# A change to a kernel

A Trainium2 kernel in raw Bass. Each change is traced through the code before it is run; then its result is given, and at the end why.

## The inputs

From the reference program:

~~~python
D_MODEL = 1024
BATCH = 1
SEQ = 256
DEPTH = 2
N_MIXERS = 2
N_META = 16
GDN_HEADS = 8
GDN_HEAD_DIM = 128
GDN_WIDTH = GDN_HEADS * GDN_HEAD_DIM
GDN_CONV = 4
CHUNK = 64
META_PAD = (-N_META) % CHUNK
SC_WIDTH = D_MODEL
SC_CONV = 3
D_FF = 2816
FFN_CONV = 3
N_LAYERS_A = (DEPTH + 1) // 2
N_LAYERS_B = DEPTH // 2
ALPHA = (2.0 * DEPTH) ** 0.25
BETA_INIT = (8.0 * DEPTH) ** -0.25
LN_EPS = 1e-5
RMS_EPS = 1e-6
L2_EPS = 1e-6
DEPTH_2 = 1
FOURIER_GROUPS = 4
FOURIER_WIDTH = D_MODEL // 2
FOURIER_GROUP_DIM = FOURIER_WIDTH // FOURIER_GROUPS
MLA_HEADS = 8
QK_NOPE_DIM = 64
QK_ROPE_DIM = 32
V_HEAD_DIM = (D_MODEL // 2) // MLA_HEADS
Q_LORA_RANK = 384
KV_LORA_RANK = 256
Q_BLOCK = 128
ROPE_THETA = 10000.0
NORM_EPS = 1e-6
N_ADA = 9
W_IN_COLS = FOURIER_WIDTH + Q_LORA_RANK + KV_LORA_RANK + QK_ROPE_DIM + 2 * D_MODEL
SPLIT_1 = FOURIER_WIDTH
SPLIT_2 = SPLIT_1 + Q_LORA_RANK
SPLIT_3 = SPLIT_2 + KV_LORA_RANK
SPLIT_4 = SPLIT_3 + QK_ROPE_DIM
_drawn_inputs = setup_inputs
def setup_inputs(seed=0):
    out = dict(first_inputs(seed))
    for name, value in second_inputs(seed + 1).items():
        if name != "x":
            out[name + "_2"] = value
    return out
def setup_inputs(seed=0):
    import zlib
    import numpy as np
    out = dict(_drawn_inputs(seed))
    spreads = {}
    factors = {'a_norm': 8.0,
     'ada_b_2': 4.644,
     'ffn1_norm_2': 8.0,
     'mix_norm_2': 8.0,
     'q_norm_2': 8.0,
     'w_q_up_2': 8.0,
     'kv_norm_2': 8.0,
     'w_kv_up_2': 4.573,
     'w_mla_out_2': 4.599,
     'ffn2_norm_2': 64.0,
     'final_norm_2': 8.847}
    for name, (base, spread) in spreads.items():
        noise = np.random.default_rng([zlib.crc32(name.encode()), seed]).standard_normal(out[name].shape)
        drawn = base * np.exp(spread * noise) if base else spread * noise
        out[name] = __import__('jax').numpy.asarray(drawn.astype(out[name].dtype))
    for name, factor in factors.items():
        out[name] = (out[name] * factor).astype(out[name].dtype)
    return out
~~~

## The kernel

This version passes the check below. Parts that the changes do not touch are left out, as marked.

~~~python
from contextlib import ExitStack
import numpy as np
import concourse.bass as bass
from concourse import mybir
F32 = mybir.dt.float32
F32R = mybir.dt.float32r
I32 = mybir.dt.int32
ALU = mybir.AluOpType
ACT = mybir.ActivationFunctionType
AX = mybir.AxisListType
P = 128
D = 1024
# ... lines 13 to 18 left out
HEADS = 8
NBLK = 2 * HEADS + 1
MB = NBLK - 1
GROUPS = [(0, 4), (4, 4), (8, 4), (12, 4), (16, 1)]
ALPHA = (2.0 * 2) ** 0.25
LN_EPS, RMS_EPS, L2_EPS, NORM_EPS = 1e-5, 1e-6, 1e-6, 1e-6
SM_SCALE = 96 ** -0.5
# ... lines 26 to 31 stand in the diff
]
OPENS_AT = {g: i for i, (l, g) in enumerate(s for s in STEPS if s[0] == 0)}
MERGE_AT = {m: i for i, m in enumerate(s for s in STEPS if s[0] > 0)}
WIDE_GATES = 4
# ... lines 36 to 41 stand in the diff
LATE_SPLITS = {16: 0, 18: 1, 21: 2}
def step_at(j):
    return STEPS[j] if 0 <= j < len(STEPS) else (None, None)
def turns_of(j):
    late = [step_at(j - 3)] if step_at(j - 3)[0] else []
    first = [step_at(j - 2)] if step_at(j - 2)[0] == 0 else []
    return [(l, g) for l, g in late + first if (l + 1, g) in MERGE_AT]
TURNS = [m for j in range(len(STEPS) + 3) for m in turns_of(j)]
TURN_AT = {m: i for i, m in enumerate(TURNS)}
# ... lines 51 to 55 left out
SLOTS = 4
SLOT_BLOCKS = FT // 2
U_V, U_Z = 2 * KT, 3 * KT
# ... lines 59 to 61 left out
def plan():
# ... lines 63 to 68 left out
    ]:
        out.append(Phase(name, first, units, blocks))
# ... lines 71 to 88 left out
LN_PHASES = ("a_out", "down0", "b_out", "down1")
RAW_TILES = {"a_out": 3, "down0": 2, "b_out": 3, "down1": 2}
SHIFT_TILES = 2
LO_AT = {2: 0, 8: KT}
SHIFT_A = 96
# ... lines 94 to 100 stand in the diff
    global _at
    _at += n
    return _at - n
V_ACONV = _place(24 * 4)
V_FCONV = _place(2 * FT * 3)
# ... lines 106 to 118 left out
def build(nc, io):
    ctx = ExitStack()
    with ctx:
        sem = lambda name: ctx.enter_context(nc.semaphore(name))
# ... lines 123 to 126 left out
        def new(name, shape, dt=F32):
# ... lines 128 to 151 left out
        cm = new("cm", [P, N_CONST, P])
# ... lines 153 to 161 left out
        gt = new("gt", [P, NBLK, P])
        bn = new("bn", [P, NBLK, P])
        ex_at = spot[0]
        ex = new("ex", [P, NBLK, P])
        ca = new("ca", [P, NBLK, P])
        gu = new("gu", [P, NBLK, P])
        st = new("st", [P, HEADS, P])
        assert spot[0] <= ring_at
        sqs = at("sqs", [P, 2 * NBLK, P], F32, ex_at)
        ktm = at("ktm", [P, NBLK, P], F32, xb_at)
        ot = gt
        rr = at("rr", [P, HEADS, P], F32, ring_at)
        vn = at("vn", [P, HEADS, P], F32, ring_at + HEADS * P * 4)
# ... lines 175 to 208 left out
        ps = [ctx.enter_context(nc.psum_tensor(f"ps{i}", [P, 512], F32)) for i in range(8)]
        raw_loaded = [sem(f"raw_loaded{s}") for s in range(SLOTS)]
        hi_split = sem("hi_split")
        lo_split = sem("lo_split")
        unit_done = sem("unit_done")
        tiles_read = sem("tiles_read")
        ld_x, ld_small, ld_cm, ld_ada = sem("ld_x"), sem("ld_small"), sem("ld_cm"), [sem("ld_ada0"), sem("ld_ada1")]
        ld_c = sem("ld_c")
        ada_done = sem("ada_done")
        rhs_hi, rhs_ready = sem("rhs_hi"), sem("rhs_ready")
        a_tap, a_conv, a_act = sem("a_tap"), sem("a_conv"), sem("a_act")
        f_tap, f_conv, f_gate, hid_hi, hid_ready = sem("f_tap"), sem("f_conv"), sem("f_gate"), sem("hid_hi"), sem("hid_ready")
        mean_mm, xc_ready, sq_ready, var_mm, y_ready, hf_ready = (sem(n) for n in ("mean_mm", "xc_ready", "sq_ready", "var_mm", "y_ready", "hf_ready"))
        sum_ready, guess_ready, eps_ready = sem("sum_ready"), sem("guess_ready"), sem("eps_ready")
        dve_step, act_step = sem("dve_step"), sem("act_step")
        out_done = sem("out_done")
        sums = sb[:, 1, :]
        v_ready, sq_sum, rest_col, rest_row, rstd_col, rstd_row = (sem(n) for n in ("v_ready", "sq_sum", "rest_col", "rest_row", "rstd_col", "rstd_row"))
        ident = cm[:, C_IDENT, :]
        ones = cm[:, C_ONES, :]
        def v1(i):
            return vec[:, i:i + 1] if isinstance(i, int) else vec[:, bass.ds(i, 1)]
# ... lines 231 to 237 stand in the diff
        four1, pf_ready, four2, f_hi, f_ready = (sem(n) for n in ("four1", "pf_ready", "four2", "f_hi", "f_ready"))
        q_mm, q_read, k_mm, k_read, v_mm, v_read = (sem(n) for n in ("q_mm", "q_read", "k_mm", "k_read", "v_mm", "v_read"))
        rope_ready, s_mm, m_ready2, p_exp, p_ready, t_mm, t_read, o_mm, o_hi, o_ready, gates_ready, lat_v, lat_guess, late_g, late_u = (sem(n) for n in ("rope_ready", "s_mm", "m_ready2", "p_exp", "p_ready", "t_mm", "t_read", "o_mm", "o_hi", "o_ready", "gates_ready", "lat_v", "lat_guess", "late_g", "late_u"))
        ld_dft, ang_ready, cs_ready, y_hi, y_lo = (sem(n) for n in ("ld_dft", "ang_ready", "cs_ready", "y_hi", "y_lo"))
        c_ready, b_tap, lo_added = sem("c_ready"), sem("b_tap"), sem("lo_added")
# ... lines 243 to 247 left out
        def sc(at_, n):
            return small[:, at_:at_ + n]
        def groups_of(n):
            return 2 if n == SEQ else 3
        def group(n, j):
            o = j * P if (j + 1) * P <= n else n - P
            return slice(o, o + P)
        def first_of(bank, g):
            return ps[bank][:, 0:g * P].rearrange("p (g n) -> p g n", n=P)[:, :, 0]
# ... lines 257 to 263 left out
        def shifts(i):
            return small[:, 3 * KT * i:3 * KT * i + KT].unsqueeze(2).to_broadcast([P, KT, 2])
# ... lines 266 to 268 left out
            return lambda m: small[:, 3 * KT * i + m:3 * KT * i + m + 1]
        def blocks_at(kind, b0, n):
            at_ = kind * MB * P + b0 * P
            return kvq[:, at_:at_ + n * P] if b0 < MB else kvqm[:, kind * P:(kind + 1) * P]
        def gate_places(g):
# ... lines 274 to 281 stand in the diff
            if not blocks:
                return
            act.wait_ge(raw_loaded[s], t * 16 + 16)
            if not isinstance(t, int) or t:
                act.wait_ge(unit_done, t * SLOTS + (s + 1 - SLOTS))
            nc.scalar.activation(whi[:, s, 0:blocks * P], raw[:, s, 0:blocks * P], ACT.Copy).then_inc(hi_split, 1)
# ... lines 288 to 293 left out
        def steps(eng, phase, body, done=0):
            t0, n = phase.first // SLOTS, phase.units // SLOTS
            after = BLOCKS_AFTER.get(phase.name, 0)
            whole = n if after == phase.blocks else n - 1
            with eng.Fori(done, whole) as i:
                body(i + t0, i, phase.blocks)
# ... lines 300 to 306 stand in the diff
            def __call__(self, instruction):
                instruction.then_inc(self.s, 1)
                self.n += 1
                return self.n
# ... lines 311 to 314 left out
        def _(sp):
# ... lines 316 to 325 left out
            for p in PHASES:
                t0, n = p.first // SLOTS, p.units // SLOTS
                begin = 0
                if p.first == 0:
                    load(p, 0, 0)
                    sp.dma_start(cm[:], io["cm"]).then_inc(ld_cm, 16)
# ... lines 332 to 339 left out
        def _(pool):
            for g, i in OPENS_AT.items():
                b0, n = GROUPS[g]
                pool.wait_ge(mm_cb, i + 1)
# ... lines 344 to 349 stand in the diff
            for o in range(2):
                pool.dma_start(ring[:, o, :], io["ada_w"][o]).then_inc(ld_ada[o], 16)
            with pool.Fori(1, ADA_OPS // 2) as i:
                for o in range(2):
# ... lines 354 to 358 left out
        def _(act):
            mine = Steps(act, act_step)
            def rhs_round(version, k, src, n):
                nc.scalar.activation(hhi[:, k, 0:n], src, ACT.Copy).then_inc(rhs_hi, 1)
# ... lines 363 to 408 left out
            nc.scalar.activation(sqs_flat[:, 2 * MB * P:2 * NBLK * P], kvqm[:, 0:2 * P], ACT.Square).then_inc(sq_gdn, 1)
            def a_v(u):
                s = u % SLOTS
                act.wait_ge(unit_done, u + 1)
                nc.scalar.activation(tb[:, s % 2, :], ps[s][:, 0:TOK], ACT.Copy, scale=col(u * 4 + (V_ACONV + 3))).then_inc(a_tap, 1)
            def a_next_hi(u):
                split_hi(act, u // SLOTS + 1, u % SLOTS, KT)
            for u in range(U_V, U_Z - 1):
# ... lines 417 to 420 left out
            a_v(U_Z - 1)
            def turned(m):
                l, g = m
                b0, n = GROUPS[g]
                i = TURN_AT[m]
# ... lines 426 to 432 stand in the diff
                nc.scalar.activation(ex[:, b0:b0 + n, :], ex[:, b0:b0 + n, :], ACT.Exp).then_inc(d_exp, 1)
                nc.scalar.activation(gt[:, b0:b0 + n, :], ps[4][:, 0:n * P].rearrange("p (b t) -> p b t", t=P), ACT.Exp).then_inc(d_exp, 1)
            def turned_rows(f):
                kind, g = ROWS[f]
                b0, n = GROUPS[g]
                act.wait_ge(mm_tr, f + 1)
                for j in range(n):
                    b = b0 + j
                    last = nc.scalar.activation(blocks_at(2, b, 1) if kind else ktm[:, b, :], ps[6][:, j * P:(j + 1) * P], ACT.Copy,
                                                scale=S_(2 if kind else 15)[:, b:b + 1])
                last.then_inc(tr_read, 1)
            def early_z(u):
                act.wait_ge(unit_done, u + 1)
                nc.scalar.activation(zs[:, u - U_Z, :], ps[u % SLOTS][:, TOK - N_A:TOK], ACT.Copy).then_inc(tiles_read, 1)
                a_next_hi(u)
            def late_silu():
                a_silu(U_Z - 1, 1)
                act.wait_ge(tiles_read, SLOTS + U_Z + EARLY_Z)
                nc.scalar.activation(zs[:, 0:EARLY_Z, :], zs[:, 0:EARLY_Z, :], ACT.Silu)
            def meta_values():
                act.wait_ge(mm_v0, 1)
                nc.scalar.activation(vn[:, 7, :], ps[4][:, 0:P], ACT.Copy).then_inc(v0_read, 1)
                for h in range(HEADS):
                    last = nc.scalar.activation(rr[:, h, :], ps[4][:, 0:P], ACT.Copy, scale=vec[:, V_HEAD + h:V_HEAD + h + 1])
                last.then_inc(vm_ready, 1)
# ... lines 458 to 470 stand in the diff
                        a_next_hi(U_Z - 1)
                    if j < EARLY_Z:
                        early_z(U_Z + j)
                if j == LATE_SILU:
                    late_silu()
                if j in ROWS_AT:
                    turned_rows(ROWS_AT[j])
# ... lines 478 to 483 left out
            def a_z(u):
                s = u % SLOTS
                act.wait_ge(unit_done, u + 1)
                nc.scalar.activation(zs[:, u - U_Z, :], ps[s][:, TOK - N_A:TOK], ACT.Silu).then_inc(tiles_read, 1)
                split_hi(act, u // SLOTS + 1, s, KT)
            for c in range(2):
                a_z(U_Z + 2 * c + EARLY_Z)
                for q in range(2):
                    act.wait_ge(mm_vn, 2 * c + q + 1)
                    nc.scalar.activation(vn[:, 4 * q:4 * q + 4, :], ps[6 + q][:, :], ACT.Copy).then_inc(vn_ready, 1)
                a_z(U_Z + 2 * c + EARLY_Z + 1)
                if c:
                    act.wait_ge(o_read, 3)
                    nc.scalar.activation(ex[:, MB, :], ot[:, MB, :], ACT.Square)
                    nc.scalar.activation(ex[:, 0:MB:2, :], ot[:, 0:MB:2, :], ACT.Square).then_inc(sq_gdn, 1)
                for q in range(2):
                    act.wait_ge(mm_o, 2 * c + q + 1)
                    nc.scalar.activation(ot[:, 8 * q + c:8 * q + 8:2, :],
                                         ps[6 + q][:, :].rearrange("p (b t) -> p b t", t=P), ACT.Copy).then_inc(o_read, 1)
            act.wait_ge(o_read, 5)
            nc.scalar.activation(ex[:, 1:MB:2, :], ot[:, 1:MB:2, :], ACT.Square).then_inc(sq_gdn, 1)
            a_z(U_Z + 7)
            for h in range(HEADS):
                act.wait_ge(og_ready, h + 1)
                nc.scalar.activation(hhi[:, h, 0:N_A], ogb[:, h, :], ACT.Copy).then_inc(rhs_hi, 1)
            def act_hidden(name, n, taps=None):
                def body(t, i, blocks):
                    for p in range(2):
# ... lines 512 to 514 left out
                        if taps is not None:
                            c = j + CONV_AT[name]
                            nc.scalar.activation(tb[:, p, 0:n], ps[s0][:, 0:n], ACT.Copy, scale=col(j * 3 + taps)).then_inc(f_tap, 1)
# ... lines 518 to 525 left out
                        nc.scalar.activation(ahi[:, j, 0:n], ab[:, p, 0:n], ACT.Copy).then_inc(hid_hi, 1)
# ... lines 527 to 589 left out
            def act_hidden_late(name, split_ahead=0):
                def body(t, i, blocks, split=0):
                    for p in range(2):
# ... lines 593 to 601 left out
                        nc.scalar.activation(ahi[:, j, 0:SEQ], ab[:, p, 0:SEQ], ACT.Copy).then_inc(hid_hi, 1)
# ... lines 603 to 624 left out
            def b_cx(t, i, blocks):
                for p in range(2):
                    act.wait_ge(unit_done, t * SLOTS + (2 * p + 1))
                    act.wait_ge(tiles_read, t * SLOTS + (2 * p + SLOTS))
                    nc.scalar.activation(tb[:, p, 0:N_F0], ps[2 * p][:, 0:N_F0], ACT.Copy).then_inc(f_tap, 1)
                    split_hi(act, t + 1, 2 * p, blocks)
                    split_hi(act, t + 1, 2 * p + 1, blocks)
            def b_gate(t, i, blocks):
                for s in range(SLOTS):
                    split_hi(act, t + 1, s, blocks)
                    act.wait_ge(tiles_read, t * SLOTS + (SLOTS + s + 1))
                    nc.scalar.activation(ahi[:, i * SLOTS + s, 0:N_B], ab[:, s % 2, 0:N_B], ACT.Copy).then_inc(hid_hi, 1)
# ... lines 637 to 658 left out
            for u in range(X_GA):
                act.wait_ge(unit_done, MIX.first + u + 1)
                b_ = ps[u % SLOTS]
                if u == 0:
                    nc.scalar.activation(krot[64:96, :], b_[64:96, 0:SEQ], ACT.Copy).then_inc(tiles_read, 1)
                elif u < X_UF:
                    nc.scalar.activation(lat[:, u - X_LAT, :], b_[:, 0:SEQ], ACT.Copy).then_inc(tiles_read, 1)
                    act.wait_ge(tiles_read, SLOTS + MIX.first + u + 1)
                    nc.scalar.activation(lsq[:, u - X_LAT, :], lat[:, u - X_LAT, :], ACT.Square).then_inc(ls_sq, 1)
                else:
                    nc.scalar.activation(uf[:, u - X_UF, :], b_[:, 0:SEQ], ACT.Copy).then_inc(tiles_read, 1)
# ... lines 670 to 673 left out
            for j in range(5):
                act.wait_ge(lat_y, j + 1)
                nc.scalar.activation(lhi[:, j, :], lat[:, j, :], ACT.Copy, scale=col(V_QN + j)).then_inc(lat_hi, 1)
# ... lines 677 to 683 left out
            for j in range(4):
# ... lines 685 to 688 left out
                nc.scalar.activation(qt[0:96, 2 * j:2 * j + 2, :], ps[4 + j][0:96, :].rearrange("p (g n) -> p g n", n=SEQ), ACT.Copy).then_inc(q_read, 1)
            mix_splits(X_K, 3)
            for j in range(2):
# ... lines 692 to 695 left out
                nc.scalar.activation(vt[:, j, :], ps[4 + j][:, :], ACT.Copy).then_inc(v_read, 1)
# ... lines 697 to 699 left out
            for j in range(4):
                act.wait_ge(four1, j + 1)
                nc.scalar.activation(pf[:, j // 2, 2 * (j % 2):2 * (j % 2) + 2, :],
                                     ps[4 + j][:, :].rearrange("p (g n) -> p g n", n=SEQ), ACT.Copy).then_inc(pf_ready, 1)
            for u in range(X_GB + 2, X_GB + 4):
                gate_unit(u, u - X_GB + 4, ACT.Sigmoid)
            for g in range(4):
                act.wait_ge(four2, g + 1)
                nc.scalar.activation(fhi[:, g, :], ps[4 + g][:, 0:SEQ], ACT.Copy).then_inc(f_hi, 1)
            for u in range(X_GB + 4, X_GC):
                gate_unit(u, u - X_GB + 4, ACT.Sigmoid)
            for h in range(HEADS + 2):
# ... lines 712 to 724 left out
                if 0 <= h - 1 < HEADS:
# ... lines 726 to 729 left out
                    nc.scalar.activation(pt[:, g % 2, :, :], ps[6 + g % 2][:, :].rearrange("p (c n) -> p c n", n=SEQ), ACT.Copy).then_inc(t_read, 1)
                if h >= 2:
                    g = h - 2
                    half = slice((g % 2) * 64, (g % 2) * 64 + 64)
                    act.wait_ge(o_mm, g + 1)
                    nc.scalar.activation(ohi[half, g // 2, :], ps[6 + g % 2][half, 0:SEQ], ACT.Copy).then_inc(o_hi, 1)
            nc.scalar.activation(gates[:, 12:16, :], gates[:, 12:16, :], ACT.Sigmoid).then_inc(gates_ready, 1)
            for u in range(X_MO, X_OUT):
# ... lines 738 to 740 left out
                nc.scalar.activation(yhi[:, m:m + 2, :], xb[:, m:m + 2, 0:SEQ], ACT.Copy).then_inc(y_hi, 1)
            nc.scalar.activation(hhi[:, :, SEQ:N_SH], shifts(2), ACT.Copy)
            for m in range(KT):
# ... lines 744 to 748 left out
                nc.scalar.activation(hhi[:, m, 0:SEQ], hf[:, m, 0:SEQ], ACT.Copy, scale=a_of(2)(m)).then_inc(rhs_hi, 1)
# ... lines 750 to 756 left out
        def _(dve):
            mine = Steps(dve, dve_step)
            def step(instruction):
                mine(instruction)
                mine.after()
# ... lines 762 to 801 left out
            nc.vector.tensor_copy(abm[0:16, :].rearrange("p (h t) -> p h t", t=META),
                                  abt[0:16, 0:META].unsqueeze(1).to_broadcast([16, HEADS, META])).then_inc(ab_ready, 1)
# ... lines 804 to 859 left out
            for u in range(U_V + 3, U_Z - 1):
                d_v(u)
            def gate_diff(g):
                b0, n = GROUPS[g]
                dve.wait_ge(mm_gb if g < WIDE_GATES else mm_cb, OPENS_AT[g] + 1)
                for j in range(n):
                    last = nc.vector.scalar_tensor_tensor(ex[:, b0 + j, :], ps[4][:, j * P:(j + 1) * P], S_(7)[:, b0 + j:b0 + j + 1],
                                                          never[:, int(b0 == MB), :], ALU.subtract, ALU.min)
                last.then_inc(d_diff, 1)
            def gate_products(g):
                b0, n = GROUPS[g]
# ... lines 871 to 874 left out
                for j in range(n):
                    b, at_ = b0 + j, slice(j * P, (j + 1) * P)
                    nc.vector.scalar_tensor_tensor(bn[:, b, :], kk[:, at_], rk[:, b:b + 1], ex[:, b, :], ALU.mult, ALU.mult)
                    last = nc.vector.scalar_tensor_tensor(ca[:, b, :], kq[:, at_], rk[:, b:b + 1], ex[:, b, :], ALU.mult, ALU.mult)
                step(last)
                nc.vector.tensor_tensor(of(bn), of(bn), scale, ALU.mult).then_inc(m_ready, 1)
# ... lines 881 to 900 stand in the diff
                    add_y(step_at(j - 2))
                if l == 0:
                    gate_diff(g)
                if step_at(j - 1)[0] == 0:
                    first_inverse(step_at(j - 1)[1])
                if j == 0:
                    conv(U_Z - 1, (U_Z - 1) % SLOTS)
# ... lines 908 to 911 left out
                if j in LATE_SPLITS:
                    d_z(U_Z - 1 + LATE_SPLITS[j])
            for c in range(2):
                for q in range(2):
                    r = 2 * c + q
                    dve.wait_ge(mm_ks, r + 1)
                    for j in range(4):
                        h = 4 * q + j
                        b = 2 * h + c
                        last = nc.vector.scalar_tensor_tensor(rr[:, h, :], ps[4 + q][:, j * P:(j + 1) * P], S_(16)[:, b:b + 1],
# ... lines 922 to 925 left out
                if c == 0:
                    for q in range(2):
# ... lines 928 to 933 left out
                        last.then_inc(s_ready, 1)
# ... lines 935 to 937 left out
            for parity in range(2):
                at_, n = ODD_SUMS * parity, len(range(parity, NBLK, 2))
# ... lines 940 to 945 left out
            for g in (4, 0, 1, 2, 3):
                b0, n = GROUPS[g]
                dve.wait_ge(mm_gb, len(GROUPS) + (1 if g == 4 else g + 2))
# ... lines 949 to 966 left out
            def dve_residual(norm, name, n, off):
# ... lines 968 to 991 left out
                for m in range(KT):
# ... lines 993 to 996 left out
                    bank = ps[(u - per + 1) % SLOTS][:, 0:n]
# ... lines 998 to 1000 left out
                    if m < raw_tiles and name == "down1":
                        nc.vector.tensor_tensor(x_of(m), h_of(m), bank, ALU.add).then_inc(tiles_read, per)
                        if m < SHIFT_TILES:
                            sum_up(m)
                    elif m < raw_tiles:
                        nc.vector.scalar_tensor_tensor(x_of(m), h_of(m), ALPHA, bank, ALU.mult, ALU.add).then_inc(tiles_read, per)
                        if m < SHIFT_TILES:
                            sum_up(m)
                    else:
                        nc.vector.tensor_tensor(x_of(m), h_of(m), bank, ALU.add).then_inc(xc_ready, 1)
# ... lines 1011 to 1282 left out
            for j in range(5):
                at_ = 0 if j < 3 else SEQ
                nc.vector.tensor_tensor(lat[:, j, :], lat[:, j, :], wide(ab)[:, at_:at_ + SEQ], ALU.mult).then_inc(lat_y, 1)
# ... lines 1286 to 1322 left out
            for h in range(HEADS + 2):
# ... lines 1324 to 1344 left out
                if h >= 2:
                    g = h - 2
                    half = slice((g % 2) * 64, (g % 2) * 64 + 64)
                    dve.wait_ge(o_hi, g + 1)
                    nc.vector.tensor_tensor(olo[half, g // 2, :], ps[6 + g % 2][half, 0:SEQ], ohi[half, g // 2, :], ALU.subtract).then_inc(o_ready, 1)
# ... lines 1350 to 1382 left out
        def _(pe):
# ... lines 1384 to 1455 left out
            nc.tensor.matmul(ps[7][:, 96 + MB:96 + NBLK], cm[:, C_SAME_META, :], g_[:, MB:NBLK], start=True, stop=True).then_inc(mm_cum, 1)
# ... lines 1457 to 1460 left out
            k_b = lambda b: blocks_at(0, b, 1)
            q_b = lambda b: blocks_at(1, b, 1)
            v_b = lambda b: blocks_at(2, b, 1)
# ... lines 1464 to 1474 left out
            token_sum(7, sqs[:, 2 * MB + 1, :], NBLK + MB).then_inc(mm_norm, 1)
# ... lines 1476 to 1481 left out
            def gate_mm(g):
# ... lines 1483 to 1486 left out
                else:
                    pe.wait_ge(m_ready, i)
# ... lines 1489 to 1491 left out
                for j in range(n):
                    b, at_ = b0 + j, slice(j * P, (j + 1) * P)
                    nc.tensor.matmul(kk[:, at_], k_b(b), k_b(b), start=True, stop=True)
                    last = nc.tensor.matmul(kq[:, at_], k_b(b), q_b(b), start=True, stop=True)
                last.then_inc(mm_cb, 1)
            def turn_rows(f):
                kind, g = ROWS[f]
                b0, n = GROUPS[g]
                if f == 0:
                    pe.wait_ge(m_ready, WIDE_GATES)
                else:
                    pe.wait_ge(tr_read, f)
                if kind:
                    pe.wait_ge(a_act, 3 * KT)
                for j in range(n):
                    last = nc.tensor.transpose(ps[6][:, j * P:(j + 1) * P], (v_b if kind else k_b)(b0 + j), ident)
                last.then_inc(mm_tr, 1)
            def x_mm(m):
                (l, g), j = m, MERGE_AT[m]
                b0, n = GROUPS[g]
                pe.wait_ge(tu_ready, TURN_AT[l - 1, g] + 1)
                if j > 1:
                    pe.wait_ge(x_ready, j - 1)
# ... lines 1515 to 1532 stand in the diff
                b0, n = GROUPS[g]
                if l == 0:
                    pe.wait_ge(gu0_ready, OPENS_AT[g] + 1)
                else:
                    pe.wait_ge(gu_ready, MERGE_AT[m] + 1)
                if i == ONE_BANK_TURNS:
                    pe.wait_ge(m_ready, WIDE_GATES)
                free = i if i < ONE_BANK_TURNS else i - 1
# ... lines 1541 to 1562 stand in the diff
                    turn(m)
                if l == 0:
                    gate_mm(g)
                    if j < EARLY_Z:
                        one(U_Z + j)
                elif l:
                    x_mm((l, g))
                if j in ROWS_AT:
                    turn_rows(ROWS_AT[j])
                if j == META_V0:
                    meta_v0()
                if j == META_S0:
# ... lines 1575 to 1592 stand in the diff
                    for j in range(4):
                        h = 4 * q + j
                        last = nc.tensor.matmul(ps[6 + q][:, j * P:(j + 1) * P], gu[:, 2 * h + c, :], rr[:, h, :], start=True, stop=True)
                    last.then_inc(mm_vn, 1)
                one(U_Z + 2 * c + EARLY_Z + 1)
                for q in range(2):
                    pe.wait_ge(vn_ready, 2 * c + q + 1)
                    if c == 0:
                        for j in range(4):
                            h = 4 * q + j
                            last = nc.tensor.matmul(ps[4 + q][:, j * P:(j + 1) * P], ktm[:, 2 * h, :], vn[:, h, :], start=True, stop=True)
                        last.then_inc(mm_ds, 1)
                    for j in range(4):
                        h = 4 * q + j
                        nc.tensor.matmul(ps[6 + q][:, j * P:(j + 1) * P], st[:, h, :], q_b(2 * h + c), start=True, stop=False)
                        last = nc.tensor.matmul(ps[6 + q][:, j * P:(j + 1) * P], vn[:, h, :], ca[:, 2 * h + c, :], start=False, stop=True)
                    last.then_inc(mm_o, 1)
            for parity in range(2):
                pe.wait_ge(o_read, 3 + 2 * parity)
                pe.wait_ge(sq_gdn, U_V + 2 + parity)
                for i, b in enumerate(range(parity, NBLK, 2)):
                    last = token_sum(5, ex[:, b, :], ODD_SUMS * parity + i)
            last.then_inc(mm_norm, 1)
            one(U_Z + 7)
            pe.wait_ge(tiles_read, SLOTS + U_Z + KT)
            pe.wait_ge(cols_ready, 2)
            for g in (4, 0, 1, 2, 3):
                spread(ps[[1, 4, 5, 6, 0][g]], *GROUPS[g], 12).then_inc(mm_gb, 1)
            def down(name, n, norm=None):
# ... lines 1622 to 1642 left out
                def half(t, s, also=None):
# ... lines 1644 to 1666 left out
            def pe_norm(i, n):
                if i in (4, 6):
                    pe.wait_ge(sum_ready, SUMS_AT[i] + KT)
                    nc.tensor.matmul(ps[5][:, 0:n], cm[:, C_MEAN, :], sums[:, 0:n], start=True, stop=True).then_inc(var_mm, 1)
# ... lines 1671 to 1674 left out
                row(7, SC_RSTD, n, rstd_col, {5: 5, 7: 6}[i]).then_inc(rstd_row, 1)
# ... lines 1676 to 1684 left out
            def row(bank, at_, n, ready, count):
# ... lines 1686 to 1689 left out
            def shift_mm(i, n):
                pe.wait_ge(sum_ready, SUMS_AT[i] + SHIFT_TILES)
                nc.tensor.matmul(ps[4][:, 0:n], cm[:, C_MEAN, :], sums[:, 0:n], start=True, stop=True).then_inc(mean_mm, 1)
# ... lines 1693 to 1698 left out
            def last_tile_mm(i, n):
# ... lines 1700 to 1713 left out
                row(6, SC_REST, n, rest_col, i + 1).then_inc(rest_row, 1)
                keep_busy(IDLE_PRODUCTS[i][0])
                row(7, SC_RSTD, n, rstd_col, i + 1).then_inc(rstd_row, 1)
# ... lines 1717 to 1776 left out
            for u in range(SLOTS, X_GA + 2):
                mix_tile(u, "rms1")
                if u == X_UF + 1:
                    for j in range(5):
                        pe.wait_ge(ls_sq, j + 1)
                        at_ = 0 if j < 3 else SEQ
# ... lines 1783 to 1831 left out
            for h in range(HEADS + 2):
# ... lines 1833 to 1854 left out
                if h >= 2:
                    g = h - 2
                    pe.wait_ge(t_read, g + 1)
                    half = (g % 2) * 64
                    for kc in range(2):
                        last = nc.tensor.matmul(ps[6 + g % 2][half:half + 64, 0:SEQ], vt[:, kc, g * 64:(g + 1) * 64], pt[:, g % 2, kc, :], start=kc == 0, stop=kc == 1)
# ... lines 1861 to 1867 left out
            for k in range(KT):
                pe.wait_ge(y_lo, k // 2 + 1)
                w = slice(k * P, (k + 1) * P)
# ... lines 1871 to 1876 left out
            for u in range(X_OUT + 3, MIX.units):
                unit(M0 + u // SLOTS, u % SLOTS, KT, SEQ, lambda k: yhi[:, k, :], lambda k: ylo[:, k, :])
            stream(PH["up3"], N_SH, "rms2", norm=6)
            down("down3", SEQ, norm=7)
def constants():
# ... lines 1882 to 1890 stand in the diff
    return w.reshape(k // P, P, n // P, P).transpose(2, 1, 0, 3).reshape(n // P, P, k)
def pairs_of(a, b):
    return np.stack([blocks_of(a), blocks_of(b)], 1).reshape(-1, P, a.shape[0])
def halves_of(w):
    n = w.shape[1] // P
    return blocks_of(w).reshape(n, P, 2, SLOT_BLOCKS * P).transpose(0, 2, 1, 3).reshape(2 * n, P, SLOT_BLOCKS * P)
def lay_out(a):
    f = {}
    x = np.concatenate([a["meta"], a["x"][0]], 0)
# ... lines 1900 to 1902 left out
    f["w_a_in"] = np.concatenate([blocks_of(m) for m in (k, q, v, z)])
    f["w_ab"] = ba.reshape(KT, P, 16).transpose(1, 0, 2)
    f["w_a_out"] = blocks_of(a["a_w_out"][0])
    b, c, xv = np.split(a["b_w_in"][0], 3, axis=1)
# ... lines 1907 to 1909 left out
    for l in range(2):
        u, g = np.split(a["ffn_w_up"][l], 2, axis=1)
# ... lines 1912 to 1928 left out
    for at_, v_ in ((V_ALOG, a["a_log"][0]), (V_DT, a["a_dt_bias"][0])):
# ... lines 1930 to 1988 left out
~~~

## The check

Each version is built for the chip and then run in the instruction-level simulator with its race detector on. The run must end, and the outputs must be finite and agree with the reference within bounds. A version can fail by a data race, a semaphore race, a deadlock, NaN or inf, wrong values, a read of memory that it has not written, or a refusal by the build. The simulator fills memory that was never written with NaN and refuses most reads of bytes that still belong to an earlier tile.

## Change 1, to the kernel above

~~~diff
--- before.py
+++ after.py
@@ -26,6 +26,9 @@
 PI_IN = float(np.nextafter(np.float32(np.pi), np.float32(0)))
 TWO_PI = (6.28125, 0.0019350051879882812, 3.019916050e-7)
 LEVELS = 7
+TOP, HALF = LEVELS - 1, P // 2
+LOW, HIGH = slice(0, HALF), slice(HALF, P)
+HALVES = (LOW, HIGH)
 STEPS = [
     (0, 0), (0, 1), (0, 2), (0, 3), (1, 0), (1, 1), (0, 4), (1, 2), (1, 3), (2, 0), (2, 1), (1, 4), (2, 2), (2, 3), (3, 0), (3, 1),
     (2, 4), (3, 2), (3, 3), (4, 0), (4, 1), (3, 4), (4, 2), (4, 3), (5, 0), (5, 1), (5, 2), (5, 3), (6, 0), (6, 1), (6, 2), (6, 3),
@@ -36,6 +39,7 @@
 AFTER_GATES = 5
 ROWS_AT = {7: 0, 9: 1, 11: 2, 13: 3, 14: 4, 16: 5, 18: 6, 19: 7, 22: 8, 24: 9}
 ROWS = [(0, g) for g in range(5)] + [(1, g) for g in (4, 0, 1, 2, 3)]
+TOP_GROUPS = 4
 LATE_SILU, META_V0, META_S0, META_O0 = 14, 24, 26, 28
 EARLY_Z = 3
 ODD_SUMS = 144
@@ -94,7 +98,7 @@
 X_LAT, X_UF, X_GA, X_Q, X_K, X_V, X_GB, X_GC, X_FO, X_MO, X_OUT = 1, 6, 10, 14, 17, 19, 20, 28, 32, 36, 40
 RHS_AT = {"x": 0, "gdn": 8, "ln0": 16, "ln1": 24, "ln2": 32, "rms0": 40, "rms1": 48, "rms2": 56}
 C_IDENT, C_MEAN, C_ONES, C_CAUSAL, C_CAUSAL_META, C_SAME_META, C_LEVEL = range(7)
-C_PAIR = C_LEVEL
+C_PAIR, C_DIAG = C_LEVEL, C_LEVEL + TOP
 N_CONST = C_LEVEL + LEVELS
 _at = 0
 def _place(n):
@@ -231,7 +235,7 @@
         mm_ab, ab_ready, mm_gate, g_dve, g_act, gl_ready, mm_cum = (sem(n) for n in ("mm_ab", "ab_ready", "mm_gate", "g_dve", "g_act", "gl_ready", "mm_cum"))
         sq_gdn, mm_norm, cols_ready, d_diff, d_exp, m_ready = (sem(n) for n in ("sq_gdn", "mm_norm", "cols_ready", "d_diff", "d_exp", "m_ready"))
         mm_gb, mm_cb, mm_tr, tr_read, mm_x, x_ready, mm_y, tu_ready, gu0_ready, qg_ready = (sem(n) for n in ("mm_gb", "mm_cb", "mm_tr", "tr_read", "mm_x", "x_ready", "mm_y", "tu_ready", "gu0_ready", "qg_ready"))
-        gu_ready, mm_turn = sem("gu_ready"), sem("mm_turn")
+        gu_ready, mm_turn, unfolded, gu_clear = sem("gu_ready"), sem("mm_turn"), sem("unfolded"), sem("gu_clear")
         mm_v0, v0_read, vm_ready, mm_s0, mm_o0, s_ready = (sem(n) for n in ("mm_v0", "v0_read", "vm_ready", "mm_s0", "mm_o0", "s_ready"))
         mm_ks, r_ready, mm_vn, vn_ready, mm_ds, mm_o, o_read, og_ready = (sem(n) for n in ("mm_ks", "r_ready", "mm_vn", "vn_ready", "mm_ds", "mm_o", "o_read", "og_ready"))
         mods_ready, ls_sq, lat_mm, lat_y, lat_hi, lat_ready = (sem(n) for n in ("mods_ready", "ls_sq", "lat_mm", "lat_y", "lat_hi", "lat_ready"))
@@ -274,8 +278,12 @@
             if g < WIDE_GATES:
                 return ps[6][:, :], ps[7][:, :], ps[5][:, :]
             return ps[5][:, P:2 * P], ps[5][:, 2 * P:3 * P], ps[5][:, 0:P]
+        def y_bank(j):
+            return ps[5] if j > 1 and j % 2 else ps[2]
         def turn_bank(i):
             return ps[7] if i >= ONE_BANK_TURNS and (i - ONE_BANK_TURNS) % 2 == 0 else ps[3]
+        def halves_at(bank, n, part=slice(0, P)):
+            return bank[part, 0:n * HALF].rearrange("p (b t) -> p b t", t=HALF)
         def S_(i):
             return small[:, i * NBLK:(i + 1) * NBLK]
         def split_hi(act, t, s, blocks):
@@ -300,7 +308,7 @@
             if whole < n:
                 body(n - 1 + t0, n - 1, after)
         def bcast(row, n):
-            return row.unsqueeze(1).to_broadcast([P, n, row.shape[-1]])
+            return row.unsqueeze(1).to_broadcast([row.shape[0], n, row.shape[-1]])
         class Steps:
             def __init__(self, eng, s):
                 self.eng, self.s, self.n = eng, s, 0
@@ -344,6 +352,11 @@
                 pool.wait_ge(d_exp, 2 * i + 2)
                 q_ = blocks_at(1, b0, n)
                 nc.gpsimd.tensor_tensor(q_, q_, gt[:, b0:b0 + n, :].rearrange("p b t -> p (b t)"), ALU.mult).then_inc(qg_ready, 1)
+            for g in range(TOP_GROUPS):
+                b0, n = GROUPS[g]
+                pool.wait_ge(unfolded, g + 1)
+                pool.wait_ge(mm_y, MERGE_AT[TOP, g] + 1)
+                nc.gpsimd.memset(gu[HIGH, b0:b0 + n, LOW], 0.0).then_inc(gu_clear, 1)
             pool.wait_ge(rhs_ready, RHS_AT["gdn"] + HEADS)
             pool.dma_start(cb[:], io["c"]).then_inc(ld_c, 16)
             pool.wait_ge(tiles_read, SLOTS + PH["up0"].first)
@@ -426,7 +439,12 @@
                 if l == 0:
                     act.wait_ge(qg_ready, OPENS_AT[g] + 1)
                 act.wait_ge(mm_turn, i + 1)
-                nc.scalar.activation(gt[:, b0:b0 + n, :], turn_bank(i)[:, 0:n * P].rearrange("p (b t) -> p b t", t=P), ACT.Copy).then_inc(tu_ready, 1)
+                part = LOW if l == TOP - 1 else slice(0, P)
+                nc.scalar.activation(gt[part, b0:b0 + n, LOW], halves_at(turn_bank(i), n, part), ACT.Copy).then_inc(tu_ready, 1)
+            def unfold(g):
+                b0, n = GROUPS[g]
+                act.wait_ge(gu_ready, MERGE_AT[TOP - 1, g] + 1)
+                nc.scalar.activation(gu[HIGH, b0:b0 + n, HIGH], gu[HIGH, b0:b0 + n, LOW], ACT.Copy).then_inc(unfolded, 1)
             def gate_exps(g):
                 b0, n = GROUPS[g]
                 act.wait_ge(d_diff, OPENS_AT[g] + 1)
@@ -458,13 +476,15 @@
             def meta_state():
                 for q in range(2):
                     act.wait_ge(mm_s0, q + 1)
-                    nc.scalar.activation(st[:, 4 * q:4 * q + 4, :], ps[5 - q][:, :], ACT.Copy).then_inc(s_ready, 1)
+                    nc.scalar.activation(st[:, 4 * q:4 * q + 4, :], ps[6 - 2 * q][:, :], ACT.Copy).then_inc(s_ready, 1)
             def meta_out():
                 act.wait_ge(mm_o0, 1)
-                nc.scalar.activation(ot[:, MB, :], ps[5][:, 0:P], ACT.Copy).then_inc(o_read, 1)
+                nc.scalar.activation(ot[:, MB, :], ps[6][:, 0:P], ACT.Copy).then_inc(o_read, 1)
             for j in range(len(STEPS)):
                 for m in turns_of(j):
                     turned(m)
+                    if m[0] == TOP - 1:
+                        unfold(m[1])
                 if STEPS[j][0] == 0:
                     gate_exps(STEPS[j][1])
                     if j == 0:
@@ -881,20 +901,28 @@
             def first_inverse(g):
                 b0, n = GROUPS[g]
                 dve.wait_ge(m_ready, OPENS_AT[g] + 1)
-                step(nc.vector.tensor_tensor(gu[:, b0:b0 + n, :], bn[:, b0:b0 + n, :], bcast(cm[:, C_PAIR, :], n), ALU.mult))
-                nc.vector.tensor_tensor(gu[:, b0:b0 + n, :], gu[:, b0:b0 + n, :], bcast(ident, n), ALU.add).then_inc(gu0_ready, 1)
+                for half in HALVES:
+                    last = nc.vector.tensor_tensor(gu[half, b0:b0 + n, LOW], bn[half, b0:b0 + n, half], bcast(cm[half, C_PAIR, LOW], n), ALU.mult)
+                step(last)
+                nc.vector.tensor_tensor(gu[:, b0:b0 + n, LOW], gu[:, b0:b0 + n, LOW], bcast(cm[:, C_DIAG, LOW], n), ALU.add).then_inc(gu0_ready, 1)
             def mask_x(m):
                 (l, g), j = m, MERGE_AT[m]
                 b0, n = GROUPS[g]
                 dve.wait_ge(mm_x, j + 1)
-                nc.vector.tensor_tensor(ex[:, b0:b0 + n, :], ps[j % 2][:, 0:n * P].rearrange("p (b t) -> p b t", t=P),
-                                        bcast(cm[:, C_LEVEL + l, :], n), ALU.mult).then_inc(x_ready, 1)
+                if l == TOP:
+                    nc.vector.tensor_scalar(ex[HIGH, b0:b0 + n, LOW], halves_at(ps[j % 2], n, HIGH), -1.0, None, ALU.mult).then_inc(x_ready, 1)
+                else:
+                    nc.vector.tensor_tensor(ex[:, b0:b0 + n, LOW], halves_at(ps[j % 2], n),
+                                            bcast(cm[:, C_LEVEL + l, LOW], n), ALU.mult).then_inc(x_ready, 1)
             def add_y(m):
                 (l, g), j = m, MERGE_AT[m]
                 b0, n = GROUPS[g]
                 dve.wait_ge(mm_y, j + 1)
-                nc.vector.tensor_tensor(gu[:, b0:b0 + n, :], gu[:, b0:b0 + n, :],
-                                        ps[2][:, 0:n * P].rearrange("p (b t) -> p b t", t=P), ALU.add).then_inc(gu_ready, 1)
+                if l == TOP:
+                    nc.vector.tensor_copy(gu[LOW, b0:b0 + n, HIGH], halves_at(y_bank(j), n, LOW)).then_inc(gu_ready, 1)
+                else:
+                    nc.vector.tensor_tensor(gu[:, b0:b0 + n, LOW], gu[:, b0:b0 + n, LOW],
+                                            halves_at(y_bank(j), n), ALU.add).then_inc(gu_ready, 1)
             for j in range(len(STEPS) + 2):
                 l, g = step_at(j)
                 if step_at(j - 2)[0]:
@@ -1515,18 +1543,30 @@
                 else:
                     pe.wait_ge(tiles_read, SLOTS + U_Z + j + 1)
                 for b in range(b0, b0 + n):
-                    last = nc.tensor.matmul(ps[j % 2][:, (b - b0) * P:(b - b0 + 1) * P], bn[:, b, :], gt[:, b, :], start=True, stop=True)
+                    to = slice((b - b0) * HALF, (b - b0 + 1) * HALF)
+                    if l == TOP:
+                        last = nc.tensor.matmul(ps[j % 2][HIGH, to], bn[LOW, b, HIGH], gt[LOW, b, LOW], start=True, stop=True)
+                    else:
+                        for half in HALVES:
+                            last = nc.tensor.matmul(ps[j % 2][half, to], bn[half, b, half], gt[half, b, LOW], start=True, stop=True)
                 last.then_inc(mm_x, 1)
             def y_mm(m):
                 (l, g), j = m, MERGE_AT[m]
                 b0, n = GROUPS[g]
                 pe.wait_ge(x_ready, j + 1)
-                if j:
-                    pe.wait_ge(gu_ready, j)
+                if j == 0:
+                    pe.wait_ge(tiles_read, SLOTS + U_Z + EARLY_Z)
                 else:
-                    pe.wait_ge(tiles_read, SLOTS + U_Z + EARLY_Z)
+                    pe.wait_ge(gu_ready, j if j < 3 else j - 1)
+                if j == 3:
+                    pe.wait_ge(m_ready, len(GROUPS))
                 for b in range(b0, b0 + n):
-                    last = nc.tensor.matmul(ps[2][:, (b - b0) * P:(b - b0 + 1) * P], ex[:, b, :], gu[:, b, :], start=True, stop=True)
+                    to = slice((b - b0) * HALF, (b - b0 + 1) * HALF)
+                    if l == TOP:
+                        last = nc.tensor.matmul(y_bank(j)[LOW, to], ex[HIGH, b, LOW], gu[HIGH, b, LOW], start=True, stop=True)
+                    else:
+                        for half in HALVES:
+                            last = nc.tensor.matmul(y_bank(j)[half, to], ex[half, b, LOW], gu[half, b, LOW], start=True, stop=True)
                 last.then_inc(mm_y, 1)
             def turn(m):
                 (l, g), i = m, TURN_AT[m]
@@ -1541,22 +1581,43 @@
                 if free > 0:
                     pe.wait_ge(tu_ready, free)
                 for b in range(b0, b0 + n):
-                    last = nc.tensor.transpose(turn_bank(i)[:, (b - b0) * P:(b - b0 + 1) * P], gu[:, b, :], ident)
+                    to = slice((b - b0) * HALF, (b - b0 + 1) * HALF)
+                    if l == TOP - 1:
+                        last = nc.tensor.transpose(turn_bank(i)[LOW, to], gu[LOW, b, LOW], ident[LOW, LOW])
+                        continue
+                    for half in HALVES:
+                        last = nc.tensor.matmul(turn_bank(i)[half, to], gu[half, b, LOW], ident[half, half], start=True, stop=True)
                 last.then_inc(mm_turn, 1)
             def meta_v0():
                 pe.wait_ge(gu_ready, MERGE_AT[3, 4] + 1)
                 pe.wait_ge(tr_read, ROWS.index((1, 4)) + 1)
-                nc.tensor.matmul(ps[4][:, 0:P], gu[:, MB, :], v_b(MB), start=True, stop=True).then_inc(mm_v0, 1)
+                for half in HALVES:
+                    last = nc.tensor.matmul(ps[4][half, 0:P], gu[half, MB, LOW], v_b(MB)[half, :], start=True, stop=True)
+                last.then_inc(mm_v0, 1)
             def meta_s0():
                 pe.wait_ge(vm_ready, 1)
+                pe.wait_ge(tr_read, len(ROWS_AT))
                 for q in range(2):
-                    nc.tensor.matmul(ps[5 - q][:, :], ktm[:, MB, :], rr[:, 4 * q:4 * q + 4, :], start=True, stop=True).then_inc(mm_s0, 1)
+                    nc.tensor.matmul(ps[6 - 2 * q][:, :], ktm[:, MB, :], rr[:, 4 * q:4 * q + 4, :], start=True, stop=True).then_inc(mm_s0, 1)
             def meta_o0():
                 pe.wait_ge(v0_read, 1)
                 pe.wait_ge(s_ready, 1)
-                nc.tensor.matmul(ps[5][:, 0:P], vn[:, 7, :], ca[:, MB, :], start=True, stop=True).then_inc(mm_o0, 1)
+                nc.tensor.matmul(ps[6][:, 0:P], vn[:, 7, :], ca[:, MB, :], start=True, stop=True).then_inc(mm_o0, 1)
+            def ks_mm(c):
+                if c == 0:
+                    pe.wait_ge(o_read, 1)
+                for q in range(2):
+                    pe.wait_ge(s_ready, 2 * c + q + 1 if c else 2)
+                    if c == 0 and q:
+                        pe.wait_ge(gu_ready, len(MERGE_AT) - 1)
+                    for j in range(4):
+                        h = 4 * q + j
+                        last = nc.tensor.matmul(ps[4 + q][:, j * P:(j + 1) * P], k_b(2 * h + c), st[:, h, :], start=True, stop=True)
+                    last.then_inc(mm_ks, 1)
             for j in range(len(STEPS) + 2):
                 l, g = step_at(j)
+                if j == len(STEPS) + 1:
+                    ks_mm(0)
                 if step_at(j - 2)[0]:
                     y_mm(step_at(j - 2))
                 for m in turns_of(j):
@@ -1575,18 +1636,16 @@
                     meta_s0()
                 if j == META_O0:
                     meta_o0()
-            pe.wait_ge(gu_ready, len(MERGE_AT))
-            pe.wait_ge(qg_ready, len(GROUPS))
-            pe.wait_ge(tr_read, len(ROWS_AT))
-            pe.wait_ge(o_read, 1)
+            pe.wait_ge(tu_ready, len(TURNS))
             for c in range(2):
-                for q in range(2):
-                    pe.wait_ge(s_ready, 2 * c + q + 1 if c else 2)
-                    for j in range(4):
-                        h = 4 * q + j
-                        last = nc.tensor.matmul(ps[4 + q][:, j * P:(j + 1) * P], k_b(2 * h + c), st[:, h, :], start=True, stop=True)
-                    last.then_inc(mm_ks, 1)
+                if c:
+                    ks_mm(c)
                 one(U_Z + 2 * c + EARLY_Z)
+                if c == 0:
+                    pe.wait_ge(gu_ready, len(MERGE_AT))
+                    pe.wait_ge(gu_clear, TOP_GROUPS)
+                    pe.wait_ge(qg_ready, len(GROUPS))
+                    pe.wait_ge(tr_read, len(ROWS_AT))
                 for q in range(2):
                     pe.wait_ge(r_ready, 2 * c + q + 1)
                     pe.wait_ge(o_read, 1 if c == 0 else 1 + q + 1)
@@ -1882,9 +1941,11 @@
     i, j = np.arange(P)[:, None], np.arange(P)[None, :]
     same = i // META == j // META
     out = [i == j, np.full((P, P), 1.0 / D), np.ones((P, P)), i <= j, same & (i <= j), same]
+    i, j = i % HALF, np.where(j < HALF, j, P)
     out.append(-1.0 * ((i >> 1 == j >> 1) & (i < j)))
-    for l in range(1, LEVELS):
+    for l in range(1, TOP):
         out.append(-1.0 * ((i >> (l + 1) == j >> (l + 1)) & (i >> l & 1 == 1) & (j >> l & 1 == 0)))
+    out.append(i == j)
     return np.ascontiguousarray(np.stack(out, 1).astype(np.float32))
 def blocks_of(w):
     k, n = w.shape
~~~

### Trace

1. Hunks in order.
- Constants: TOP=6, HALF=64, LOW/HIGH. TOP_GROUPS=4. C_DIAG=C_LEVEL+6.
- Semaphores `unfolded`, `gu_clear`. Helpers `y_bank` (ps2/ps5) and `halves_at`; `bcast` takes `row.shape[0]`.
- Pool: memset of `gu[HIGH,b,LOW]`.
- ACT: `turned` writes `gt[part,..,LOW]`; `unfold` copies gu; meta_state reads ps6/ps4, meta_out ps6.
- DVE: folded first_inverse, mask_x, add_y, with a TOP case.
- PE: half-size x_mm, y_mm, turn, meta_v0; meta_s0/o0 on ps6/ps4; ks_mm(0) moved to loop j=33; closing waits redistributed.
- constants(): folded masks.

2. Constants. The list holds 6 entries, then C_PAIR at 6, l=1..5 at 7..11, and `i == j` at 12. C_DIAG=6+6=12 and N_CONST=13, so shape and index agree. With i%64, columns 0..63 give each half its own 64×64 mask; columns from 64 up have j=128, and 128>>6=2 never equals i>>6=0, so they are zero. mask_x uses C_LEVEL+l only for l≤5. The `same` entries are computed before i and j are rebound. This closes.

3. Algebra. Folded gu holds the diagonal 64-block of each half in columns LOW. For l≤5, `bn[half, b, half]` as lhsT and `gt[half, b, LOW]` give the diagonal block of bnᵀ·gt, all that the old masks kept below level 6. Turn: guᵀ·ident[half,half] is the transpose of each half. At TOP the old masked block was -(bn[LOW,HIGH]ᵀ gt_LL), on partitions HIGH and columns LOW. The new x writes exactly that, and `-1.0` supplies the sign. y is ex[HIGH]ᵀ·gu_HH on partitions LOW, which belongs in columns HIGH; `tensor_copy(gu[LOW, ..., HIGH]` puts it there. No earlier value has to be added, since that block of a block-diagonal matrix is zero. Values agree.

4. Schedule numbers. STEPS has 32 entries. MERGE_AT: (1,0)=0 … (1,3)=3, (2,0)=4, (1,4)=6, (2,4)=11, (3,4)=16, (5,0..3)=19..22, (6,0..3)=23..26, so 27 merges. TURN_AT: (5,0..3)=23..26, 27 turns, made at j=27..30, inside ACT's range(32).

5. y banks. j=0,1,2 use ps2, 3 ps5, 4 ps2, 25 ps5, 26 ps2. Does the weaker wait `j if j < 3 else j - 1` free the bank? j=2 waits 2, so add_y(1) is done. j=4 waits 3, so add_y(2) is done. j=5 waits 4, so add_y(3) is done. j=26 waits 25, so add_y(24) is done. Data: gu of the same group comes from at least four merges back ((5,0)=19 to (6,0)=23), covered by j-1. Bank free: yes.

6. First use of ps5 by y: j=3, at loop 10. Gates of groups 0..3 and group 4 also used ps5. `pe.wait_ge(m_ready, len(GROUPS))` waits 5, and m_ready is raised by the op reading `scale` last. first_inverse(4) at DVE j=7 itself needs m_ready 5, so the products come no later than that, and of PE's work they need only gate_mm(4) at PE j=6. No cycle.

7. TensorE row tiles. LOW products are row tile 0 into partitions 0-63; HIGH ones row tile 64 into 64-127 of the same bank. Could this be a collision? The Trainium skill (PSUM page) quotes a vendor ban on different row tiles in one bank at the same time, while its measured error for two TensorE writes is for one bank × quadrant; here the quadrants differ. At TOP all products of one call share a row tile, and the preceding user of the bank has been read through x_ready or gu_ready. Starts 0 and 64 are legal tile positions. A residual risk remains from a stricter checker, with no line to show one.

8. DVE and ACT operands. first_inverse writes LOW then HIGH; `step(last)` waits on the second only. VectorE is a strict FIFO in the skill, so the first has also finished, and the following add then sees both. Inputs bn[half] and cm[half] start in one quadrant. bcast on a [64,64] row needs the new 64-partition shape, which it has. `tensor_scalar` from PSUM HIGH to SBUF HIGH is fp32 and legal.

9. gt. At l=5 only LOW is turned and copied, and the TOP x_mm reads only `gt[LOW, b, LOW]`. At l=0 ACT overwrites gt after `qg_ready`, so Pool's read is safe. x_mm of the same level precedes the turn on PE, so mm_turn orders the overwrite.

10. Unfold and memset. ACT unfold(0) at j=27 waits gu_ready 20, which DVE meets at j=26. It reads HIGH/LOW and writes HIGH/HIGH; the TOP y_mm only reads HIGH/LOW at the same time. Pool waits unfolded g+1 and mm_y MERGE_AT[6,g]+1 = 24..27, so both readers of HIGH/LOW have finished. The l=5 turn reads gu LOW partitions only. DVE's TOP write is LOW/HIGH, disjoint from the memset. The final reader waits gu_ready 27 and gu_clear 4, which also carries the four unfolds. All four quarters of blocks 0..15 are written. Block 16 has no HIGH columns, and its one printed reader, meta_v0, takes `gu[half, MB, LOW]`; its blocks are 16 wide, so halves suffice.

11. Meta banks. meta_s0 writes ps6 then ps4. ps6 held the row transposes: `tr_read` 10 is waited at j=26, and the last turn_rows is at j=24. ps4 held v0: vm_ready follows ACT's reads. meta_o0 rewrites ps6 after s_ready 1, which is ACT's read of ps6. The readers use 6-2q and ps6, matching.

12. ks_mm(0) at PE j=33 goes ahead of y_mm(26). ps4: s_ready 2 means ACT has read it. ps5: y(25) was there; `gu_ready` ≥ 26 is raised by DVE at j=32 after y_mm(25), issued at PE j=32. No deadlock: y_mm(26) is not needed for 26. o_read 1 comes from meta_out; its call is in left-out lines, but o_read was awaited before as well, and ACT's loop has no wait on mm_ks or y_mm(26). ks reads k blocks and st only.

13. Removed waits. gu_ready 27, qg_ready 5 and tr_read 10 formerly stood before mm_ks. DVE's r step relies on mm_ks and may read turned v rows; are those still ordered? meta_s0 waited for tr_read 10 earlier on PE, so mm_ks still implies it. The vn products come after the three re-placed waits and gu_clear. ps6 there also follows o_read 1. rr is overwritten by DVE after mm_ks, which lies after mm_s0 in PE order.

14. Units after the loop. one(27) writes ps3: `tu_ready` 27 clears all turns, and ps7 as well for vn. one(28) writes ps0: y_mm(26) waited x_ready 27. one(30) writes ps2 after gu_ready 27. ks_mm(1) waits s_ready 3 and 4, the same values as before.

15. Weighing. No fault was found. The riskiest new access is Pool's memset of `gu[HIGH, ..., LOW]` against ACT and PE readers, closed by `pool.wait_ge(unfolded, g + 1)`, the mm_y wait, and PE's `gu_clear` wait. Two lesser risks stay: a stricter rule on row tiles in one bank, and unseen lines. The forecast is that the version passes.

Verdict before the run: it passes the check (chance of passing: 86 in 100).

### Result

The version passed the check. It also gave the right result on a Trainium2 chip.

## Why change 1 passed

A near version failed with a data race:

~~~text
PsumBankConflict: PSUM bank conflict (core 0): DVE READ(ps2) and the earlier PE WRITE(ps2) both use PSUM bank 2, partitions 0-31, and nothing orders them: the earlier instruction is PE instruction #826 and engine DVE is only synchronized with PE instructions through #817.
Prior Instruction I-6835 :  PE Matmult out=[dt.float32@ps2_set+384:[[512, 64], [1, 64]]] in=[dt.float32@gu_73_set+768:[[2176, 64], [1, 64]], dt.float32@ex_71_set+768:[[2176, 64], [1, 64]]] start_tensor_calc=True stop_tensor_calc=True tile_size=(64, 64) tile_position=(0, 0) 
[cut]
~~~

From that version to this one:

~~~diff
--- before.py
+++ after.py
@@ -279,10 +279,10 @@
                 return ps[6][:, :], ps[7][:, :], ps[5][:, :]
             return ps[5][:, P:2 * P], ps[5][:, 2 * P:3 * P], ps[5][:, 0:P]
-        def y_half(j):
-            return j % 2 * 4 * HALF
+        def y_bank(j):
+            return ps[5] if j > 1 and j % 2 else ps[2]
         def turn_bank(i):
             return ps[7] if i >= ONE_BANK_TURNS and (i - ONE_BANK_TURNS) % 2 == 0 else ps[3]
-        def halves_at(bank, n, part=slice(0, P), at_=0):
-            return bank[part, at_:at_ + n * HALF].rearrange("p (b t) -> p b t", t=HALF)
+        def halves_at(bank, n, part=slice(0, P)):
+            return bank[part, 0:n * HALF].rearrange("p (b t) -> p b t", t=HALF)
         def S_(i):
             return small[:, i * NBLK:(i + 1) * NBLK]
@@ -477,8 +477,8 @@
                 for q in range(2):
                     act.wait_ge(mm_s0, q + 1)
-                    nc.scalar.activation(st[:, 4 * q:4 * q + 4, :], ps[5 - q][:, :], ACT.Copy).then_inc(s_ready, 1)
+                    nc.scalar.activation(st[:, 4 * q:4 * q + 4, :], ps[6 - 2 * q][:, :], ACT.Copy).then_inc(s_ready, 1)
             def meta_out():
                 act.wait_ge(mm_o0, 1)
-                nc.scalar.activation(ot[:, MB, :], ps[5][:, 0:P], ACT.Copy).then_inc(o_read, 1)
+                nc.scalar.activation(ot[:, MB, :], ps[6][:, 0:P], ACT.Copy).then_inc(o_read, 1)
             for j in range(len(STEPS)):
                 for m in turns_of(j):
@@ -920,8 +920,8 @@
                 dve.wait_ge(mm_y, j + 1)
                 if l == TOP:
-                    nc.vector.tensor_copy(gu[LOW, b0:b0 + n, HIGH], halves_at(ps[2], n, LOW, y_half(j))).then_inc(gu_ready, 1)
+                    nc.vector.tensor_copy(gu[LOW, b0:b0 + n, HIGH], halves_at(y_bank(j), n, LOW)).then_inc(gu_ready, 1)
                 else:
                     nc.vector.tensor_tensor(gu[:, b0:b0 + n, LOW], gu[:, b0:b0 + n, LOW],
-                                            halves_at(ps[2], n, at_=y_half(j)), ALU.add).then_inc(gu_ready, 1)
+                                            halves_at(y_bank(j), n), ALU.add).then_inc(gu_ready, 1)
             for j in range(len(STEPS) + 2):
                 l, g = step_at(j)
@@ -1555,15 +1555,17 @@
                 b0, n = GROUPS[g]
                 pe.wait_ge(x_ready, j + 1)
-                if j > 1:
-                    pe.wait_ge(gu_ready, j - 1)
+                if j == 0:
+                    pe.wait_ge(tiles_read, SLOTS + U_Z + EARLY_Z)
                 else:
-                    pe.wait_ge(tiles_read, SLOTS + U_Z + EARLY_Z)
+                    pe.wait_ge(gu_ready, j if j < 3 else j - 1)
+                if j == 3:
+                    pe.wait_ge(m_ready, len(GROUPS))
                 for b in range(b0, b0 + n):
-                    to = slice(y_half(j) + (b - b0) * HALF, y_half(j) + (b - b0 + 1) * HALF)
+                    to = slice((b - b0) * HALF, (b - b0 + 1) * HALF)
                     if l == TOP:
-                        last = nc.tensor.matmul(ps[2][LOW, to], ex[HIGH, b, LOW], gu[HIGH, b, LOW], start=True, stop=True)
+                        last = nc.tensor.matmul(y_bank(j)[LOW, to], ex[HIGH, b, LOW], gu[HIGH, b, LOW], start=True, stop=True)
                     else:
                         for half in HALVES:
-                            last = nc.tensor.matmul(ps[2][half, to], ex[half, b, LOW], gu[half, b, LOW], start=True, stop=True)
+                            last = nc.tensor.matmul(y_bank(j)[half, to], ex[half, b, LOW], gu[half, b, LOW], start=True, stop=True)
                 last.then_inc(mm_y, 1)
             def turn(m):
@@ -1595,10 +1597,11 @@
             def meta_s0():
                 pe.wait_ge(vm_ready, 1)
+                pe.wait_ge(tr_read, len(ROWS_AT))
                 for q in range(2):
-                    nc.tensor.matmul(ps[5 - q][:, :], ktm[:, MB, :], rr[:, 4 * q:4 * q + 4, :], start=True, stop=True).then_inc(mm_s0, 1)
+                    nc.tensor.matmul(ps[6 - 2 * q][:, :], ktm[:, MB, :], rr[:, 4 * q:4 * q + 4, :], start=True, stop=True).then_inc(mm_s0, 1)
             def meta_o0():
                 pe.wait_ge(v0_read, 1)
                 pe.wait_ge(s_ready, 1)
-                nc.tensor.matmul(ps[5][:, 0:P], vn[:, 7, :], ca[:, MB, :], start=True, stop=True).then_inc(mm_o0, 1)
+                nc.tensor.matmul(ps[6][:, 0:P], vn[:, 7, :], ca[:, MB, :], start=True, stop=True).then_inc(mm_o0, 1)
             def ks_mm(c):
                 if c == 0:
@@ -1606,4 +1609,6 @@
                 for q in range(2):
                     pe.wait_ge(s_ready, 2 * c + q + 1 if c else 2)
+                    if c == 0 and q:
+                        pe.wait_ge(gu_ready, len(MERGE_AT) - 1)
                     for j in range(4):
                         h = 4 * q + j
~~~

The easiest place to break is the relaxed wait before `y_mm`. With `pe.wait_ge(gu_ready, j if j < 3 else j - 1)`, PE may write product j while DVE's `add_y` still reads product j - 1. This is safe because `y_bank(j)` puts them in different banks: from j = 2 on, even j use ps2 and odd j use ps5. Merges 0, 1 and 2 share ps2, and there the wait is the full j.

The near version waited only for j - 1 and kept both products in ps2, in two column halves chosen by `y_half`. Its message names a PE write at ps2+384, which fits 256 + 2·64, an odd merge's third block. `gu` +768 is block 6, so group 1. The DVE read is likely `add_y` of the preceding merge; the message cut does not name it. The rule is in the message and on the PSUM skill page: disjoint columns do not help, because bank and quadrant decide.

Using ps5 needed more lines. `pe.wait_ge(m_ready, len(GROUPS))` clears the gates' use. The meta products that the near version put in ps5 move to ps6, guarded by `pe.wait_ge(tr_read, len(ROWS_AT))`. `pe.wait_ge(gu_ready, len(MERGE_AT) - 1)` holds the second half of `ks_mm(0)` until DVE has read merge 25 from ps5.

The trace in hindsight. The forecast was right. Step 5 decided it, with steps 6, 11 and 12 covering the other users of ps5, ps6 and ps4; their counts (27 merges, waits 3, 4, 25 and 26) recount correctly. The last step ranked the Pool memset as riskiest, while the near run shows the y bank was the tighter place.

Step 10 is false at "its one printed reader, meta_v0": `y_mm`, `turn` and `add_y` also read block 16 of `gu` for group 4, all in columns LOW, so its conclusion stands.

Step 7's doubt about two row tiles in one bank is settled for this kernel: the simulator accepted it and the chip gave the right result. Step 12 relied on the left-out call of `meta_out`.

To carry over. When a wait is relaxed so that a PE product overlaps the DVE read of the preceding one, check that the two lie in different PSUM banks or quadrants, not just different columns, and that every other user of the newly used bank and quadrants is ordered against it.
